# A change to a kernel

A Trainium2 kernel in raw Bass. Each change is traced through the code before it is run; then its result is given, and at the end why.

## The inputs

From the reference program:

~~~python
D_MODEL = 1024
BATCH = 1
SEQ = 256
DEPTH = 2
N_MIXERS = 2
N_DIFF = (DEPTH + 1) // 2
N_RET = DEPTH // 2
DA_HEADS = 8
DA_HEAD_DIM = 64
DA_V_DIM = 2 * DA_HEAD_DIM
Q_BLOCK = 128
RET_HEADS = 4
RET_DK = 256
RET_DV = 512
RET_CHUNK = 128
N_EXPERTS = 64
TOP_K = 8
N_GROUPS = 8
TOPK_GROUPS = 4
EXPERT_FF = 256
SHARED_FF = 256
ROUTED_SCALE = 2.5
DISPATCH_BLOCK = 128
EPS = 1e-6
kernel_name = "hybrid_diffattn_retnet_moe_adaln"
_drawn_inputs = setup_inputs
def setup_inputs(seed: int = 0) -> dict:
    key = jax.random.key(seed)
    ks = jax.random.split(key, 25)
    D, F, SF, E = D_MODEL, EXPERT_FF, SHARED_FF, N_EXPERTS
    nrm = lambda k, shape, s: jax.random.normal(k, shape, jnp.float32) * s
    gain = lambda k, shape: 1.0 + 0.02 * jax.random.normal(k, shape, jnp.float32)
    ret_in = 2 * RET_HEADS * RET_DK + 2 * RET_HEADS * RET_DV
    return {
        "x": nrm(ks[0], (BATCH, SEQ, D), 1.0),
        "c": nrm(ks[1], (BATCH, D), 1.0),
        "norm_mix": gain(ks[2], (DEPTH, D)),
        "norm_ffn": gain(ks[3], (DEPTH, D)),
        "ada_w": nrm(ks[4], (DEPTH, D, 6 * D), 0.5 * D ** -0.5),
        "ada_b": nrm(ks[5], (DEPTH, 6 * D), 0.02),
        "da_w_in": nrm(ks[6], (N_DIFF, D, 6 * DA_HEADS * DA_HEAD_DIM), D ** -0.5),
        "da_w_out": nrm(ks[7], (N_DIFF, DA_HEADS * DA_V_DIM, D), (DA_HEADS * DA_V_DIM) ** -0.5),
        "da_lq1": nrm(ks[8], (N_DIFF, DA_HEAD_DIM), 0.1),
        "da_lk1": nrm(ks[9], (N_DIFF, DA_HEAD_DIM), 0.1),
        "da_lq2": nrm(ks[10], (N_DIFF, DA_HEAD_DIM), 0.1),
        "da_lk2": nrm(ks[11], (N_DIFF, DA_HEAD_DIM), 0.1),
        "da_subln": gain(ks[12], (N_DIFF, DA_V_DIM)),
        "ret_w_in": nrm(ks[13], (N_RET, D, ret_in), D ** -0.5),
        "ret_w_out": nrm(ks[14], (N_RET, RET_HEADS * RET_DV, D), (RET_HEADS * RET_DV) ** -0.5),
        "ret_gn": gain(ks[15], (N_RET, RET_HEADS * RET_DV)),
        "router_w": nrm(ks[16], (DEPTH, D, E), D ** -0.5),
        "router_b": nrm(ks[17], (DEPTH, E), 0.01),
        "exp_w1": nrm(ks[18], (DEPTH, E, D, F), D ** -0.5),
        "exp_w3": nrm(ks[19], (DEPTH, E, D, F), D ** -0.5),
        "exp_w2": nrm(ks[20], (DEPTH, E, F, D), F ** -0.5),
        "sh_w1": nrm(ks[21], (DEPTH, D, SF), D ** -0.5),
        "sh_w3": nrm(ks[22], (DEPTH, D, SF), D ** -0.5),
        "sh_w2": nrm(ks[23], (DEPTH, SF, D), SF ** -0.5),
        "final_norm": gain(ks[24], (D,)),
    }
def setup_inputs(seed=0):
    import zlib
    import numpy as np
    out = dict(_drawn_inputs(seed))
    spreads = {}
    factors = {'da_lk1': 4.382, 'da_lq2': 4.776, 'ret_gn': 6.727, 'final_norm': 2.847}
    for name, (base, spread) in spreads.items():
        noise = np.random.default_rng([zlib.crc32(name.encode()), seed]).standard_normal(out[name].shape)
        drawn = base * np.exp(spread * noise) if base else spread * noise
        out[name] = __import__('jax').numpy.asarray(drawn.astype(out[name].dtype))
    for name, factor in factors.items():
        out[name] = (out[name] * factor).astype(out[name].dtype)
    return out
~~~

## The kernel

This version passes the check below. Parts that the changes do not touch are left out, as marked.

~~~python
import math
from contextlib import ExitStack
import concourse.bass as bass
from concourse import mybir
F32 = mybir.dt.float32
BF16 = mybir.dt.bfloat16
F32R = mybir.dt.float32r
I32 = mybir.dt.int32
ALU = mybir.AluOpType
ACT = mybir.ActivationFunctionType
AX_X = mybir.AxisListType.X
P = 128
# ... lines 13 to 15 left out
SLOTS = 64
# ... lines 17 to 24 left out
MIX0 = [kind * 4 + part for part in range(4) for kind in range(3)]
# ... lines 26 to 42 left out
def trunk(nc, x, c, norm_mix, norm_ffn, ada_w, ada_b, da_w_in, da_w_out, da_lq1, da_lk1, da_lq2, da_lk2,
          da_subln, ret_w_in, ret_w_out, ret_gn, router_w, router_b, exp_w1, exp_w3, exp_w2,
          sh_w1, sh_w3, sh_w2, final_norm, out):
    _, T, D = x.shape
    TC, KD = T // P, D // P
# ... lines 48 to 51 left out
    NH = D // 512
# ... lines 53 to 59 left out
    with ExitStack() as ctx:
# ... lines 61 to 69 left out
        X = sb("X", [P, TC, D])
# ... lines 71 to 77 left out
        arena, arena_r = sb2("arena", 12288)
        ident = sb("ident", [P, P])
        upper = sb("upper", [P, P], BF16)
        ones = sb("ones", [P, P], BF16)
        ident16 = sb("ident16", [P, P], BF16)
# ... lines 83 to 89 left out
        before = sb("before", [P, GROUPS, GROUPS])
# ... lines 91 to 108 left out
        banks = [ctx.enter_context(nc.psum_tensor(f"bank{i}", [P, 512], F32)) for i in range(8)]
        mod_dram = nc.dram_tensor("mod_dram", [DEPTH, 6, D], F32, kind="Internal").ap()
# ... lines 111 to 143 left out
        first_high = (mods_r[:, 3 * D:5 * D], HH_r[:, 0:2 * D], arena_r[:, 10240:12288])
        def high_of(key):
            kind, l, i = key
            return first_high[i] if (kind, l) == ("mix_in", 1) and i < 3 else high[kind, l][i % 2]
        rw_hi = arena_r[:, 8192:9216].rearrange("p (k m) -> p k m", k=KD)
        rw_lo = arena_r[:, 9216:10240].rearrange("p (k m) -> p k m", k=KD)
        da_junk = mods[:, 5 * D + 256:5 * D + 512].rearrange("p (b d) -> p b d", b=2)
        ret_junk = mods[:, 5 * D:5 * D + 256].bitcast(BF16)
        parts = arena[:, 0:3072].bitcast(BF16).rearrange("p (c r d) -> p c r d", c=TC, r=3)
        xg = arena[:, 8832:9856].rearrange("p (k n) -> p k n", k=KD)
        y = arena_r[:, 3072:5120].rearrange("p (r d) -> p r d", r=2)
        S = arena_r[:, 5120:5376]
        Pg = arena[:, 5376:5504].bitcast(BF16).rearrange("p (c n) -> p c n", c=TC)
# ... lines 157 to 163 stand in the diff
        wsel_of = arena[:, 5680:5686].bitcast(BF16)
        keys = arena[0:E, 5504:5568]
        above = arena[0:E, 5568:5632]
        at_rank = arena[0:E, 5632:5664].bitcast(BF16)
        key_own = arena[0:E, 5664:5665]
        rank_own = arena[0:E, 5665:5666]
        count_own = arena[0:E, 5666:5667].bitcast(BF16)
        expert_at = arena[0:1, 5504:5568].bitcast(I32)
        limits = arena[0:1, 7808:8032].rearrange("a (i y m) -> a i y m", y=2, m=7)
        limits_row = arena[0:1, 7808:8032].rearrange("a (q m) -> a q m", m=7)
        over = arena[0:1, 7552:7776].rearrange("a (q m) -> a q m", m=7)
        wrest = arena[:, 7808:7936].rearrange("p (c e) -> p c e", c=TC)
        scoreT = arena[:, 6784:7040]
        w_slot = arena[:, 10208:10209]
# ... lines 178 to 219 left out
        scored, s_ready, exp_done, a_ready, a_turned, aT_ready, pv_done, o_ready = (
            sem(n) for n in ("scored", "s_ready", "exp_done", "a_ready", "a_turned", "aT_ready", "pv_done", "o_ready"))
        o_meansq, o_root, o_normed, o_turned, oT_unused = (
            sem(n) for n in ("o_meansq", "o_root", "o_normed", "o_turned", "oT_ready"))
        o_sumsq = sem("o_sumsq")
        lam_sums, lam_exp = sem("lam_sums"), sem("lam_exp")
        decay_arg, decay_exp, decay_ready = sem("decay_arg"), sem("decay_exp"), sem("decay_ready")
        out_done, first_rows_out, x_new = sem("out_done"), sem("first_rows_out"), sem("x_new")
        part_hi, rest_ready, part_mid, parts_ready = (sem(n) for n in ("part_hi", "rest_ready", "part_mid", "parts_ready"))
        scoresT_ready, weights_ready = sem("scoresT_ready"), sem("weights_ready")
        logits_done, scores_ready, chosen_ready, ranks_done, route_ready = (
            sem(n) for n in ("logits_done", "scores_ready", "chosen_ready", "ranks_done", "route_ready"))
# ... lines 232 to 238 stand in the diff
        routed_done = sem("routed_done")
        dve_step = sem("dve_step")
        written = sem("written")
        def tile_src(key):
            kind, l, i = key
            if kind == "ada":
                s, q = i // 4, i % 4
                return ada_w[l].rearrange("(p k) n -> p k n", k=KD)[:, 2 * q:2 * q + 2, s * D:(s + 1) * D]
            if kind == "mix_in":
                w, at = (da_w_in[0], MIX0[i]) if l == 0 else (ret_w_in[0], i)
                return w.rearrange("(p k) n -> p k n", k=KD)[:, :, at * 256:(at + 1) * 256]
            if kind == "mix_out":
# ... lines 251 to 270 left out
        proj0_bank = {i: banks[7 * (n % 2)] for n, (kind, i) in enumerate(turns) if kind == "proj"}
        proj1_bank = {i: banks[3 + ((i + 3) % 4 if i < 16 else (i + 1) % 2)] for i in range(24)}
        ada_bank = {k: banks[7 * (n % 2)] for n, (kind, k) in enumerate(turns) if kind == "ada"}
# ... lines 274 to 289 left out
        def _(sp):
# ... lines 291 to 307 left out
            def pair_used(l, t, q):
                if t == 0:
                    passes_of(l, q)
                if t in (0, 4):
                    sp.wait_ge(U[l]["up_done" if t == 0 else "down1"], sp.snap(units[l], min_val=1, max_val=255))
# ... lines 313 to 362 left out
        def _(pool):
# ... lines 364 to 377 left out
            step(nc.gpsimd.memset(ident[:, :], 0.0))
            step(nc.gpsimd.affine_select(out=ident[:, :], in_=ident[:, :], compare_op=ALU.not_equal, fill=1.0, base=0,
# ... lines 380 to 384 left out
            nc.gpsimd.tensor_copy(ident16[:, :], ident[:, :])
# ... lines 386 to 395 left out
            for first, last, rank0 in BIG_RANKS:
                nc.gpsimd.iota(rank_at[:, first:last, 0:2], pattern=[[2, last - first], [1, 2]], base=rank0, channel_multiplier=0,
# ... lines 398 to 465 left out
            for l in range(DEPTH):
# ... lines 467 to 476 left out
                if l == 1:
                    pool.wait_ge(x_new, 6)
                    pool.dma_start(gains[:, 4, :], final_norm.rearrange("(a d) -> a d", a=1).broadcast_to([P, D])
                                   ).then_inc(last_gain, 16)
                pool.wait_ge(route_ready, l + 1)
                unit = pool.alloc_register(f"pool_unit{l}")
                pool.reg_mov(unit, 0)
                with pool.Fori(0, STEPS) as it:
                    for kind in range(2):
                        n = pool.value_load(npass[0:1, bass.ds(it * 2 + kind, 1)], min_val=1, max_val=(4, 8)[kind])
                        pair = [pool.value_load(expert_at[0:1, bass.ds(it * 4 + 2 * kind + j, 1)], min_val=0, max_val=E - 1)
                                for j in range(2)]
# ... lines 489 to 494 stand in the diff
                                    pass_base.rearrange("p a b -> p (a b)")[:, bass.ds(i * TC + 4 * TC * kind, TC)], ALU.add)
                            ins.then_inc(u["cols_ready"], 1)
                            pool.wait_ge(weights_ready, l + 1)
                            for j in range(2):
                                nc.gpsimd.tensor_copy(wsel_of[:, 6 * j:6 * j + 6], wparts_of[:, bass.ds(pair[j] * 6, 6)])
                            pool.wait_ge(u["cols_ready"], g + 1)
                            pool.reg_add(unit, unit, 1)
                            for j in range(2):
                                for tc in range(TC):
                                    m = TC * j + tc
                                    if kind == 0:
                                        ins = nc.gpsimd.tensor_scalar(Pg[:, tc, SLOTS * j:SLOTS * (j + 1)], slot_no[:, :],
                                                                      rk[:, m:m + 1], None, ALU.is_equal)
                                    else:
                                        ins = nc.gpsimd.tensor_scalar(
                                            Pg[:, tc, :].rearrange("p (b j s) -> p j b s", b=2, j=2)[:, j],
                                            slot_no[:, 0:SLOTS // 2].unsqueeze(1).to_broadcast([P, 2, SLOTS // 2]),
                                            rk[:, m:m + 1], None, ALU.is_equal)
                            ins.then_inc(u["onehot_ready"], 1)
                if l == 0:
                    pool.wait_ge(routed_done, 2)
# ... lines 516 to 529 left out
        def _(act):
# ... lines 531 to 537 left out
            def load_root_table():
                nc.scalar.activation(lexp[:, 0:1], ident[:, 0:1], ACT.Sqrt)
# ... lines 540 to 555 left out
            def evict_hT():
# ... lines 557 to 566 left out
                def round_high(m):
# ... lines 568 to 571 left out
                    nc.scalar.copy(hT_hi[:, 2 * m:2 * m + 2, :], hT_full[:, 2 * m:2 * m + 2, :]).then_inc(hT_rounded, 1)
# ... lines 573 to 581 left out
            def round_w(*key):
                if key in split:
                    arrived(act, where[key])
                    nc.scalar.copy(high_of(key), slot(where[key])).then_inc(w_hi, 1)
# ... lines 586 to 594 left out
            def evict_proj(dst, func=None):
# ... lines 596 to 598 left out
                if func is None:
                    nc.scalar.copy(dst, src).then_inc(proj_out, 1)
# ... lines 601 to 608 left out
            def round_rw(l):
                act.wait_ge(late_consts_in, 16 * 5)
                act.wait_ge(rows_stored, 192)
                nc.scalar.copy(rw_hi, rw[:, :, :]).then_inc(rw_rounded, 1)
            def moe(l):
                norm_stats()
                round_w("shared", l, 1)
                nc.scalar.activation(lexp[:, 0:1], ident[:, 0:1], ACT.Sigmoid)
                release_ada(7 if l == 0 else 9)
                evict_hT()
                def part_high(tc):
                    nc.scalar.copy(parts[:, tc, 0, :], h[:, tc, :]).then_inc(part_hi, 1)
# ... lines 621 to 624 left out
                nc.scalar.activation(lexp[:, 0:1], ident[:, 0:1], ACT.Silu)
                act.wait_ge(sh_up, l + 1)
                nc.scalar.activation(sg, banks[0][:, :], ACT.Silu).then_inc(sh_silu, 1)
                release(2)
                for tc in range(TC):
                    act.wait_ge(rest_ready, TC * l + tc + 1)
                    nc.scalar.copy(parts[:, tc, 1, :], h[:, tc, :]).then_inc(part_mid, 1)
# ... lines 632 to 635 left out
                unit = act.alloc_register(f"act_unit{l}")
                act.reg_mov(unit, 0)
                with act.Fori(0, STEPS) as it:
                    for kind in range(2):
                        n = act.value_load(npass[0:1, bass.ds(it * 2 + kind, 1)], min_val=1, max_val=(4, 8)[kind])
                        F = (256, P)[kind]
                        with act.Fori(0, n):
                            g = act.snap(unit, min_val=0, max_val=254)
                            act.wait_ge(u["gathered"], g * 2 + 1)
                            for k in range(4):
                                to, got = xg[:, k, :], banks[2][:, P * k:P * k + P]
                                if kind == 1:
                                    to = to.rearrange("p (b n) -> p b n", b=2)
# ... lines 649 to 661 stand in the diff
                            act.reg_add(unit, unit, 1)
            def evict_aT(n):
                act.wait_ge(a_turned, n + 1)
                W = P * (1 + n % 2)
                nc.scalar.copy(da_aT[:, n % 2, 0:1 + n % 2, :], banks[5 + n % 2][:, 0:W].rearrange("p (b q) -> p b q", q=P)
                               ).then_inc(aT_ready, 1)
            def square_o(n):
                act.wait_ge(o_ready, n + 1)
                if n >= 2:
                    act.wait_ge(o_sumsq, n - 1)
                nc.scalar.activation(da_junk[:, n % 2, :], da_o[:, n % 2, n // 2, :], ACT.Square,
                                     accum_out=ss[:, DA_HEADS * (n % 2) + n // 2:DA_HEADS * (n % 2) + n // 2 + 1]
                                     ).then_inc(o_sumsq, 1)
# ... lines 675 to 685 left out
            def exps(n):
                W = P * (1 + n % 2)
# ... lines 688 to 728 left out
            def round_oT(m):
                act.wait_ge(oT_full, m + 1)
                nc.scalar.copy(da_oT[:, 512 * m:512 * m + 512], oT_full_at[0][:, 512 * m:512 * m + 512]).then_inc(oT_hi, 1)
# ... lines 732 to 768 left out
            nc.scalar.copy(raw2_1, ada_bank[8][:, 0:256]).then_inc(bank_rows_read, 1)
# ... lines 770 to 783 left out
            def keep_head(hd):
                for qb in range(TC):
# ... lines 786 to 790 left out
                    nc.scalar.copy(ret_o[:, qb, hd, :], banks[5 + qb][:, :]).then_inc(o_ready, 1)
            def round_yT(hd):
                act.wait_ge(oT_full, 4 + 4 * (hd + 1))
                nc.scalar.copy(ret_yT[:, :, hd, :], oT_full_at[1][:, 1024 * hd:1024 * hd + 1024].rearrange("p (c d) -> p c d", c=2)
# ... lines 795 to 833 left out
        def _(pe):
# ... lines 835 to 846 left out
            def turn_h():
                for tc in range(TC):
                    pe.wait_ge(h_ready, TC * norms[0] + tc + 1)
                    for m in range(4):
                        for kk in range(2):
                            ins = nc.tensor.transpose(
                                banks[m][:, T * kk + P * tc:T * kk + P * tc + P],
                                h[:, tc, P * (2 * m + kk):P * (2 * m + kk + 1)], ident[:, :])
# ... lines 855 to 860 left out
            def product(out, a, b, first, last):
                for i, (x1, x2) in enumerate(((0, 0), (0, 1), (1, 0))):
                    ins = nc.tensor.matmul(out, a[x1], b[x2], start=(first and i == 0), stop=(last and i == 2),
                                           skip_group_check=True)
# ... lines 865 to 888 left out
            def mix_out(l, i, tiles, src):
# ... lines 890 to 896 left out
                for b, tc in blocks:
                    for hf in range(NH):
                        ins = product(banks[4 + NH * tc + hf][:, :], src(2 * i + b, tc),
                                      [w[:, b, 512 * hf:512 * hf + 512] for w in ws], i == 0 and b == 0,
# ... lines 901 to 909 left out
            def moe(l):
# ... lines 911 to 920 left out
                for i in range(2):
                    if i == 0:
                        pe.wait_ge(scoresT_ready, l + 1)
                        for tc in range(TC):
                            ins = nc.tensor.transpose(banks[2][:, T + P * tc:T + P * tc + P], scoreT[:, P * tc:P * tc + P],
                                                      ident[:, :])
# ... lines 927 to 946 left out
                                             ).then_inc(experts_placed, 1)
                        for k in range(KD):
                            ins = product(banks[i][:, 256 * b:256 * b + 256], [w[:, k, b, :] for w in ws],
                                          [x[:, k, :] for x in hTs], k == 0, k == KD - 1)
                ins.then_inc(sh_up, 1)
                pe.wait_ge(sh_ready, l + 1)
                arrived(pe, where["shared", l, 2])
                w = tile_out(where["shared", l, 2])
                for tc in range(TC):
                    for hf in range(NH):
                        for b in range(2):
                            ins = nc.tensor.matmul(banks[4 + NH * tc + hf][:, :], shT[:, b, P * tc:P * tc + P],
                                                   w[:, b, 512 * hf:512 * hf + 512], start=(b == 0), stop=False,
# ... lines 960 to 971 stand in the diff
                unit = pe.alloc_register(f"pe_unit{l}")
                pe.reg_mov(unit, 0)
                def step_of(it, nth):
                    for kind in range(2):
                        p = 2 * nth + kind
                        t0 = MOE0[l] + 6 * (p - p // 3)
                        if p % 3 < 2:
                            w13 = [ring[(t0 + 2 * j) % RING // 2][:, :] for j in range(2)]
                            w2 = [slot(t0 + 4 + j) for j in range(2)]
                        else:
                            w13, w2 = third_w13, third[4:6]
                        w13 = [w.rearrange("p (w k n) -> p k w n", w=2, k=KD) for w in w13]
                        w2 = [w.rearrange("p (b n) -> p b n", b=2) for w in w2]
                        lanes = [(0, 0), (0, 1)] if kind == 0 else [(0, 0), (0, 1), (1, 0), (1, 1)]
                        W = P // len(lanes)
# ... lines 987 to 990 left out
                                pe.wait_ge(third_in[t], it * 32 + 16 * (10 * l + p // 3 + 1))
                        n = pe.value_load(npass[0:1, bass.ds(it * 6 + p, 1)], min_val=1, max_val=(4, 8)[kind])
                        with pe.Fori(0, n):
                            g = pe.snap(unit, min_val=0, max_val=254)
                            pe.wait_ge(u["onehot_ready"], g + 1)
                            for half in range(2):
                                if half == 1:
                                    pe.wait_ge(u["bank0_read"], g + 1)
                                for kk in range(4):
                                    for tc in range(TC):
                                        for r in range(3):
                                            ins = nc.tensor.matmul(
                                                banks[2 - 2 * half][:, P * kk:P * kk + 2 * W],
# ... lines 1004 to 1021 stand in the diff
                                        arrived_now(2 * j + 1)
                                    if kind == 0:
                                        ins = nc.tensor.matmul(banks[1][W * i:W * i + W, :], xg[:, k, W * i:W * i + W],
                                                               w13[j][:, k, :, :], start=(k == 0), stop=(k == KD - 1))
                                    else:
                                        ins = nc.tensor.matmul(banks[1][W * i:W * i + W, 0:256], xg[:, k, W * i:W * i + W],
# ... lines 1028 to 1043 stand in the diff
                                            ins = nc.tensor.matmul(banks[hf][W * j:W * j + W, :], ehT[:, b, W * j:W * j + W],
                                                                   w2[j][:, b, 512 * hf:512 * hf + 512], start=(b == 0), stop=(b == 1))
                                else:
                                    for i, (b, j) in enumerate(lanes):
                                        if hf == 0 and b == 0:
                                            arrived_now(4 + j)
                                        ins = nc.tensor.matmul(banks[hf][W * i:W * i + W, :], ehT[:, 0, W * i:W * i + W],
                                                               w2[j][:, b, 512 * hf:512 * hf + 512], start=True, stop=True,
                                                               tile_position=(0, W * i))
                                ins.then_inc(u["down0" if hf == 0 else "down1"], 1)
                            pe.reg_add(unit, unit, 1)
                with pe.Fori(0, STEPS // 3) as it:
                    for r in range(3):
                        step_of(it, r)
                step_of(STEPS // 3, 0)
                total = pe.snap(unit, min_val=PAIRS, max_val=255)
# ... lines 1060 to 1067 stand in the diff
            turn_h()
            ada(0, 1, banks[4][:, 256:512])
            pe.wait_ge(row0_ready, 2)
            for s in range(2):
                for k in range(KD):
                    for q in range(4):
                        ins = nc.tensor.matmul(banks[5][32 * q:32 * q + 32, KD * s + k:KD * s + k + 1],
                                               mrow0[:, s, k:256:KD], ident[:, 32 * q:32 * q + 1], start=True, stop=True)
            ins.then_inc(rows0_turned, 1)
            def bank_read(n):
                if n >= 0:
                    kind, i = turns[n]
                    pe.wait_ge(proj_out if kind == "proj" else bank_rows_read, i + 1)
# ... lines 1081 to 1100 left out
            def turn_a(n):
# ... lines 1102 to 1104 left out
                for kb in range(1 + n % 2):
                    ins = nc.tensor.transpose(banks[5 + n % 2][:, P * kb:P * kb + P], da_a[:, n % 2, P * kb:P * kb + P], ident[:, :])
# ... lines 1107 to 1156 left out
            def turn_o(m):
                for hh in range(2):
                    for tc in range(TC):
                        ins = nc.tensor.transpose(oT_bank[m][:, T * hh + P * tc:T * hh + P * tc + P], da_o[:, tc, 2 * m + hh, :],
                                                  ident[:, :])
# ... lines 1162 to 1216 left out
            def ret_turn(hd):
                for half in range(2):
# ... lines 1219 to 1221 left out
                    for j in range(2):
                        d = P * (2 * half + j)
                        for tc in range(TC):
                            ins = nc.tensor.transpose(yT_bank[n][:, T * j + P * tc:T * j + P * tc + P],
                                                      ret_o[:, tc, hd, d:d + P], ident[:, :])
# ... lines 1227 to 1262 left out
        def _(dve):
# ... lines 1264 to 1272 left out
            def norm_root(last=False):
                n = norms[0]
                for tc in range(TC):
                    dve.wait_ge(root, TC * n + tc + 1)
                    step(nc.vector.reciprocal(rs[:, tc:tc + 1], rs[:, tc:tc + 1]))
                    if last:
                        nc.vector.scalar_tensor_tensor(out=h[:, tc, :], in0=X[:, tc, :], scalar=rs[:, tc:tc + 1],
                                                       in1=gains[:, 4, :], op0=ALU.mult, op1=ALU.mult).then_inc(h_ready, 1)
                    else:
                        nc.vector.tensor_scalar(h[:, tc, :].rearrange("t (k p) -> t k p", k=KD),
                                                X[:, tc, :].rearrange("t (p k) -> t k p", k=KD), rs[:, tc:tc + 1], None, ALU.mult
# ... lines 1284 to 1289 left out
            def evict_hT():
                n = norms[0] - 1
                def evict(m):
                    dve.wait_ge(h_turned, 4 * n + m + 1)
                    for kk in range(2):
                        k = 2 * m + kk
                        ins = nc.vector.tensor_scalar(hT_full[:, k, :], banks[m][:, T * kk:T * kk + T],
                                                      mod_T[:, n // 2, 3 * (n % 2) + 1, k:k + 1],
                                                      mod_T[:, n // 2, 3 * (n % 2), k:k + 1], ALU.mult, ALU.add)
# ... lines 1299 to 1312 left out
            def update_x(gate, done):
                for tc in range(TC):
                    dve.wait_ge(*done[tc])
                    for hf in range(NH):
                        ins = nc.vector.tensor_tensor(h[:, tc, 512 * hf:512 * hf + 512], banks[4 + NH * tc + hf][:, :],
                                                      gains[:, gate, 512 * hf:512 * hf + 512], ALU.mult)
# ... lines 1319 to 1323 left out
            def moe(l):
# ... lines 1325 to 1348 left out
                for tc in range(TC):
                    ins = nc.vector.tensor_tensor(cmp2[:, tc, :, :], cmp2[:, tc, :, :], before[:, :, :], ALU.mult)
# ... lines 1351 to 1353 left out
                step(nc.vector.tensor_scalar(grank, grank, TOPG - 0.5, -FAR, ALU.is_gt, ALU.mult))
# ... lines 1355 to 1366 left out
                dve.wait_ge(ranks_done, l + 1)
                nc.vector.scalar_tensor_tensor(out=choice, in0=banks[3][:, 0:TC * E].rearrange("p (c e) -> p c e", c=TC),
                                               scalar=1.0, in1=chosen, op0=ALU.add, op1=ALU.mult)
                nc.vector.scalar_tensor_tensor(out=key_own, in0=banks[3][0:E, 3 * E:3 * E + 1], scalar=float(E), in1=key_col[:, :],
                                               op0=ALU.mult, op1=ALU.add)
                nc.vector.tensor_copy(count_own[:, 0:1], banks[3][0:E, 3 * E:3 * E + 1])
                step(nc.vector.scalar_tensor_tensor(out=keys, in0=banks[3][0:E, 2 * E:3 * E], scalar=float(E), in1=key_row[:, :],
                                                    op0=ALU.mult, op1=ALU.add))
                step(nc.vector.tensor_scalar(above, keys, key_own, None, ALU.is_gt))
                step(nc.vector.tensor_reduce(rank_own, above, AX_X, ALU.add))
                nc.vector.tensor_scalar(at_rank, rank_at.rearrange("e i m -> e (i m)"), rank_own, None, ALU.is_equal
                                        ).then_inc(at_rank_ready, 1)
                nc.vector.tensor_scalar(rank.rearrange("p e c -> p c e"), choice, -1.0, None, ALU.add)
# ... lines 1380 to 1385 stand in the diff
                step(nc.vector.tensor_reduce(wsum, masked, AX_X, ALU.add))
                step(nc.vector.reciprocal(winv, wsum))
                for tc in range(TC):
                    ins = nc.vector.tensor_scalar(weight[:, tc, :], masked[:, tc, :], winv[:, tc:tc + 1], ROUTED_SCALE,
                                                  ALU.mult, ALU.mult)
                step(ins)
                dve.wait_ge(experts_placed, l + 1)
                nc.vector.tensor_copy(expert_at, banks[3][0:1, 4 * E:5 * E])
                step(nc.vector.tensor_copy(count_at, banks[3][0:1, 5 * E:6 * E]))
                pairs = count_at.rearrange("a (q j) -> a j q", j=2)
                step(nc.vector.tensor_tensor(cmax, pairs[:, 0, :], pairs[:, 1, :], ALU.max))
                dve.wait_ge(limits_ready, l + 1)
                step(nc.vector.tensor_tensor(over, cmax.unsqueeze(2).to_broadcast([1, PAIRS, 7]), limits_row, ALU.is_gt))
# ... lines 1399 to 1403 left out
                nc.vector.tensor_tensor(shT, sg.rearrange("p (b t) -> p b t", b=2),
                                        banks[1][:, :].rearrange("p (b t) -> p b t", b=2), ALU.mult).then_inc(sh_ready, 1)
# ... lines 1406 to 1412 left out
                unit = dve.alloc_register(f"dve_unit{l}")
                dve.reg_mov(unit, 0)
                with dve.Fori(0, STEPS) as it:
                    for kind in range(2):
                        n = dve.value_load(npass[0:1, bass.ds(it * 2 + kind, 1)], min_val=1, max_val=(4, 8)[kind])
                        F, W = (256, P)[kind], (SLOTS, SLOTS // 2)[kind]
                        with dve.Fori(0, n):
                            g = dve.snap(unit, min_val=0, max_val=254)
                            dve.wait_ge(u["gathered"], g * 2 + 2)
                            for k in range(4, KD):
                                to, got = xg[:, k, :], banks[0][:, P * (k - 4):P * (k - 4) + P]
                                if kind == 1:
                                    to = to.rearrange("p (b n) -> p b n", b=2)
# ... lines 1426 to 1434 stand in the diff
                                                              AX_X, ALU.add)
# ... lines 1436 to 1450 stand in the diff
                                dve.wait_ge(u["y_hi"], g * 2 + hf + 1)
                                nc.vector.tensor_tensor(y[:, 1, 512 * hf:512 * hf + 512], banks[hf][:, :],
                                                        y[:, 0, 512 * hf:512 * hf + 512], ALU.subtract
                                                        ).then_inc(u[f"bank{hf}_read"], 1)
                            dve.reg_add(unit, unit, 1)
                dve.wait_ge(gates_in, (32, 48)[l])
                update_x(5, ((routed_done, 2 * l + 1), (routed_done, 2 * l + 2)))
            norm_root()
            dve.wait_ge(rows0_in, 16 * 8)
            dve.wait_ge(ada_done, 2)
            step(nc.vector.tensor_tensor(mrow0[:, 1, :], banks[4][:, 256:512], brow0[:, 1, :], ALU.add))
            nc.vector.scalar_tensor_tensor(out=mrow0[:, 1, :], in0=mrow0[:, 1, :], scalar=1.0, in1=nrow0[:, 0, :],
                                           op0=ALU.add, op1=ALU.mult).then_inc(row0_ready, 1)
# ... lines 1464 to 1468 left out
            def later_rows(k):
# ... lines 1470 to 1483 left out
                if sec % 3 == 1:
                    gain = nrowA[:, 0, :] if l == 0 else nrowB[:, sec // 3, :]
                    nc.vector.scalar_tensor_tensor(out=row, in0=row, scalar=1.0, in1=gain,
                                                   op0=ALU.add, op1=ALU.mult).then_inc(rows_ready, 1)
# ... lines 1488 to 1491 left out
            step(nc.vector.tensor_tensor(lprod, lvec[:, 0:4:2, :], lvec[:, 1:4:2, :], ALU.mult))
            nc.vector.tensor_reduce(lsum[:, :], lprod, AX_X, ALU.add).then_inc(lam_sums, 1)
            nc.vector.tensor_scalar(subs[:, :], subg[:, :], 1.0 - LAM_INIT, None, ALU.mult)
# ... lines 1495 to 1497 left out
            def finish_a(n):
                W = P * (1 + n % 2)
                dve.wait_ge(exp_done, 2 * n + 2)
                step(nc.vector.reciprocal(soft[:, 2, n, :], soft[:, 1, n, :]))
                step(nc.vector.tensor_tensor(soft[:, 2, n, 1:2], soft[:, 2, n, 1:2], nlam[:, :], ALU.mult))
                if n >= 2:
                    dve.wait_ge(a_turned, n - 1)
                step(nc.vector.tensor_scalar(da_a[:, n % 2, 0:W], da_s[:, n % 2, 0, 0:W], soft[:, 2, n, 0:1], None, ALU.mult))
                nc.vector.scalar_tensor_tensor(out=da_a[:, n % 2, 0:W], in0=da_s[:, n % 2, 1, 0:W], scalar=soft[:, 2, n, 1:2],
                                               in1=da_a[:, n % 2, 0:W], op0=ALU.mult, op1=ALU.add).then_inc(a_ready, 1)
# ... lines 1508 to 1510 left out
            def mask_scores(n):
                hd, qb = n // 2, n % 2
                W = P * (1 + qb)
# ... lines 1514 to 1518 left out
                for m in range(2):
                    ins = nc.vector.scalar_tensor_tensor(out=sn[:, m, :], in0=dist[:, T - W:T], scalar=-8.0 * slope,
                                                         in1=banks[1 + 2 * (n % 2) + m][:, 0:W], op0=ALU.mult, op1=ALU.add)
                step(ins)
                step(nc.vector.tensor_reduce(soft[:, 0, n, :], sn, AX_X, ALU.max))
                nc.vector.tensor_scalar(soft[:, 0, n, :], soft[:, 0, n, :], -0.125, None, ALU.mult).then_inc(s_ready, 1)
# ... lines 1525 to 1554 left out
            def mean_squares(some, items):
                dve.wait_ge(o_sumsq, items)
                nc.vector.tensor_scalar(some(ss), some(ss), 1.0 / P, EPS, ALU.mult, ALU.add).then_inc(o_meansq, 1)
            def normalize_o(some, heads, nth):
                dve.wait_ge(o_root, nth)
                step(nc.vector.reciprocal(some(rs), some(rs)))
                for tc in range(TC):
                    o = da_o[:, tc, heads, :]
                    ins = nc.vector.tensor_tensor(o, o, some(rs)[:, tc, :].unsqueeze(2).to_broadcast([P, o.shape[1], P]), ALU.mult)
# ... lines 1564 to 1597 left out
            def mask_ret(hd):
# ... lines 1599 to 1601 left out
                nc.vector.scalar_tensor_tensor(out=ret_s[:, 0:T], in0=banks[0][:, 0:T], scalar=RET_DK ** -0.5,
                                               in1=decay[:, hd, :], op0=ALU.mult, op1=ALU.mult)
                nc.vector.scalar_tensor_tensor(out=ret_s[:, T:T + P], in0=banks[0][:, T:T + P], scalar=RET_DK ** -0.5,
                                               in1=decay[:, hd, 0:P], op0=ALU.mult, op1=ALU.mult).then_inc(s_ready, 1)
            def gated_yT(hd):
                dve.wait_ge(proj_out, 28 + 2 * hd + 2)
                for ch in range(4 * hd, 4 * hd + 4):
                    dve.wait_ge(o_turned, 4 + ch // 2 + 1)
                    nc.vector.scalar_tensor_tensor(out=oT_full_at[1][:, T * ch:T * ch + T],
                                                   in0=yT_bank[ch // 2][:, T * (ch % 2):T * (ch % 2) + T],
                                                   scalar=gn[:, ch:ch + 1], in1=ret_sg[:, ch, :], op0=ALU.mult, op1=ALU.mult
# ... lines 1613 to 1628 left out
            nc.vector.tensor_scalar(ss[:, 0:8], ss[:, 0:8], 1.0 / 512, EPS, ALU.mult, ALU.add).then_inc(o_meansq, 1)
# ... lines 1630 to 1632 left out
            for n in range(2 * RET_HEADS):
                ins = nc.vector.tensor_scalar(ret_o[:, n % 2, n // 2, :], ret_o[:, n % 2, n // 2, :], rs[:, n:n + 1], None, ALU.mult)
# ... lines 1635 to 1657 left out
            norm_root(last=True)
# ... lines 1659 to 1662 left out
def kernel(**inputs):
# ... lines 1664 to 1669 left out
    for name in _INS:
        a = _np.ascontiguousarray(inputs[name])
        arrays[f"in_{name}_dram"] = a
        args.append(nc.dram_tensor(f"in_{name}_dram", a.shape, _mybir.dt.from_np(a.dtype), kind="ExternalInput").ap())
    for i, (shape, dtype) in enumerate(_OUTS):
        dt = _mybir.dt.from_np(_np.dtype(dtype))
        args.append(nc.dram_tensor(f"out_{i}_dram", shape, dt, kind="ExternalOutput").ap())
# ... lines 1677 to 1680 left out
~~~

## The check

Each version is built for the chip and then run in the instruction-level simulator with its race detector on. The run must end, and the outputs must be finite and agree with the reference within bounds. A version can fail by a data race, a semaphore race, a deadlock, NaN or inf, wrong values, a read of memory that it has not written, or a refusal by the build. The simulator fills memory that was never written with NaN and refuses most reads of bytes that still belong to an earlier tile.

## Change 1, to the kernel above

~~~diff
--- before.py
+++ after.py
@@ -157,7 +157,7 @@
         sg = arena[:, 5760:6272]
         eh = arena[:, 6272:6528].rearrange("p (b n) -> p b n", b=2)
         ehT = arena[:, 6528:6784].rearrange("p (b n) -> p b n", b=2)
-        marks = arena[:, 10210:10212]
+        marks = arena[:, 10210:10213]
         wparts = arena[:, 9888:10080].bitcast(BF16).rearrange("p (e c r) -> p c e r", c=TC, r=3)
         wparts_of = arena[:, 9888:10080].bitcast(BF16)
         wsel = arena[:, 5680:5686].bitcast(BF16).rearrange("p (j c r) -> p c j r", c=TC, r=3)
@@ -232,7 +232,7 @@
         at_rank_ready, experts_placed, limits_ready = (sem(n) for n in ("at_rank_ready", "experts_placed", "limits_ready"))
         sh_up, sh_silu, sh_ready, sh_down = (sem(n) for n in ("sh_up", "sh_silu", "sh_ready", "sh_down"))
         U = [{n: sem(f"{n}{l}") for n in (
-            "cols_ready", "onehot_ready", "gathered", "xg_lo", "xg_hi", "S_turned", "w_ready", "up_done", "silu_done",
+            "cols_ready", "onehot_ready", "gathered", "xg_lo", "xg_hi", "w_turned", "S_turned", "w_ready", "up_done", "silu_done",
             "eh_ready", "eh_turned", "ehT_ready", "combined", "S_ready", "down0", "down1", "y_hi", "bank0_read",
             "bank1_read")}
             for l in range(DEPTH)]
@@ -489,6 +489,7 @@
                         with pool.Fori(0, n) as i:
                             g = pool.snap(unit, min_val=0, max_val=254)
                             pool.wait_ge(u["S_turned"], g + 1)
+                            pool.wait_ge(u["w_turned"], g + 1)
                             for j in range(2):
                                 ins = nc.gpsimd.tensor_tensor(
                                     rk[:, TC * j:TC * j + TC], rank.rearrange("p e c -> p (e c)")[:, bass.ds(pair[j] * TC, TC)],
@@ -649,13 +650,12 @@
                                     got = banks[2][:, P * k:P * k + SLOTS].unsqueeze(1).to_broadcast([P, 2, SLOTS])
                                 ins = nc.scalar.activation(to, got, ACT.Identity,
                                                            scale=mod_T[:, l, 4, k:k + 1], bias=mod_T[:, l, 3, k:k + 1])
-                                if k % 2:
-                                    ins.then_inc(u["xg_lo"], 1)
+                                ins.then_inc(u["xg_lo"], 1)
                             act.wait_ge(u["up_done"], g + 1)
                             nc.scalar.activation(sg[:, 0:F], banks[1][:, 0:F], ACT.Silu).then_inc(u["silu_done"], 1)
-                            act.wait_ge(u["eh_turned"], g + 1)
-                            nc.scalar.copy(ehT[:, 0:F // P, :], banks[2][:, 0:F].rearrange("p (b n) -> p b n", n=P)
-                                           ).then_inc(u["ehT_ready"], 1)
+                            for b in range(2 - kind):
+                                act.wait_ge(u["eh_turned"], g * 2 + 1 + kind + b)
+                                nc.scalar.copy(ehT[:, b, :], banks[2 - b][:, 0:P]).then_inc(u["ehT_ready"], 1 + kind)
                             for hf in range(NH):
                                 act.wait_ge(u[f"down{hf}"], g + 1)
                                 nc.scalar.copy(y[:, 0, 512 * hf:512 * hf + 512], banks[hf][:, :]).then_inc(u["y_hi"], 1)
@@ -960,12 +960,11 @@
                                                    skip_group_check=True)
                 ins.then_inc(sh_down, 1)
                 u = U[l]
-                def combine(tc, last=False):
-                    for hf in range(NH):
-                        for r in range(2):
-                            ins = nc.tensor.matmul(banks[4 + NH * tc + hf][:, :], S[:, P * tc:P * tc + P],
-                                                   y[:, r, 512 * hf:512 * hf + 512], start=False, stop=(last and r == 1),
-                                                   skip_group_check=True)
+                def combine(tc, hf, last=False):
+                    for r in range(2):
+                        ins = nc.tensor.matmul(banks[4 + NH * tc + hf][:, :], S[:, P * tc:P * tc + P],
+                                               y[:, r, 512 * hf:512 * hf + 512], start=False, stop=(last and r == 1),
+                                               skip_group_check=True)
                     return ins
                 pe.wait_ge(parts_ready, l + 1)
                 pe.wait_ge(route_ready, l + 1)
@@ -1004,18 +1003,24 @@
                                                 parts[:, tc, r, P * (4 * half + kk):P * (4 * half + kk + 1)],
                                                 Pg[:, tc, 0:2 * W], start=(tc == 0 and r == 0), stop=(tc == TC - 1 and r == 2))
                                 ins.then_inc(u["gathered"], 1)
+                            def turn_S():
+                                for tc in range(TC):
+                                    ins = nc.tensor.matmul(banks[3][:, P * tc:P * tc + P], Pg[:, tc, :], ident16[:, :],
+                                                           start=True, stop=True)
+                                ins.then_inc(u["S_turned"], 1)
+                            def turn_eh(b):
+                                pe.wait_ge(u["eh_ready"], g * 2 + 1 + kind + b)
+                                nc.tensor.transpose(banks[2 - b][:, 0:P], eh[:, b, :], ident[:, :]).then_inc(u["eh_turned"], 1 + kind)
                             pe.wait_ge(u["S_ready"], g + 1)
-                            for tc in range(TC):
-                                nc.tensor.matmul(banks[3][:, P * tc:P * tc + P], Pg[:, tc, :], ident16[:, :],
-                                                 start=True, stop=True)
+                            if kind == 1:
+                                turn_S()
                             for tc in range(TC):
                                 ins = nc.tensor.matmul(banks[3][:, T:T + 6], Pg[:, tc, :], wsel[:, tc, :, :],
                                                        start=(tc == 0), stop=(tc == TC - 1))
-                            ins.then_inc(u["S_turned"], 1)
+                            ins.then_inc(u["w_turned"], 1)
                             pe.wait_ge(u["bank1_read"], g + 1)
                             for k in range(KD):
-                                if k % 2 == 0:
-                                    pe.wait_ge(u["xg_lo" if k < 4 else "xg_hi"], g * 2 + k // 2 % 2 + 1)
+                                pe.wait_ge(u["xg_lo" if k < 4 else "xg_hi"], g * 4 + k % 4 + 1)
                                 for i, (b, j) in enumerate(lanes):
                                     if k == 0 and b == 0:
                                         arrived_now(2 * j)
@@ -1028,16 +1033,23 @@
                                                                w13[j].rearrange("p k w (n b) -> p k b w n", b=2)[:, k, b],
                                                                start=(k == 0), stop=(k == KD - 1), tile_position=(0, W * i))
                             ins.then_inc(u["up_done"], 1)
-                            combine(0)
-                            pe.wait_ge(u["eh_ready"], g + 1)
-                            for b in range(2 - kind):
-                                ins = nc.tensor.transpose(banks[2][:, P * b:P * b + P], eh[:, b, :], ident[:, :])
-                            ins.then_inc(u["eh_turned"], 1)
-                            combine(1).then_inc(u["combined"], 1)
-                            pe.wait_ge(u["ehT_ready"], g + 1)
+                            if kind == 0:
+                                pe.wait_ge(u["w_ready"], g + 1)
+                                turn_S()
+                            combine(0, 0)
+                            combine(0, 1)
+                            turn_eh(0)
+                            combine(1, 0)
+                            if kind == 0:
+                                turn_eh(1)
+                            combine(1, 1).then_inc(u["combined"], 1)
+                            if kind == 1:
+                                pe.wait_ge(u["ehT_ready"], g * 2 + 2)
                             for hf in range(NH):
                                 if kind == 0:
                                     for b in range(2):
+                                        if hf == 0:
+                                            pe.wait_ge(u["ehT_ready"], g * 2 + 1 + b)
                                         for j in range(2):
                                             if hf == 0 and b == 0:
                                                 arrived_now(4 + j)
@@ -1060,8 +1072,9 @@
                 pe.wait_ge(u["S_ready"], total + 1)
                 pe.wait_ge(u["bank0_read"], total + 1)
                 pe.wait_ge(u["bank1_read"], total + 1)
-                combine(0, last=True).then_inc(routed_done, 1)
-                combine(1, last=True).then_inc(routed_done, 1)
+                for tc in range(TC):
+                    combine(tc, 0, last=True)
+                    combine(tc, 1, last=True).then_inc(routed_done, 1)
             pe.wait_ge(cb_ready, 1)
             ada(0, 0, banks[4][:, 0:256])
             pe.wait_ge(pool_consts, 1)
@@ -1380,6 +1393,7 @@
                 u = U[l]
                 nc.vector.memset(S.bitcast(F32), 0.0).then_inc(u["S_ready"], 1)
                 nc.vector.memset(w_slot, 0.0).then_inc(u["S_turned"], 1)
+                nc.vector.memset(marks[:, 2:3], 0.0).then_inc(u["w_turned"], 1)
                 nc.vector.memset(marks[:, 0:1], 0.0).then_inc(u["bank0_read"], 1)
                 nc.vector.memset(marks[:, 1:2], 0.0).then_inc(u["bank1_read"], 1)
                 step(nc.vector.tensor_tensor(masked, score, chosen, ALU.mult))
@@ -1426,9 +1440,8 @@
                                     got = banks[0][:, P * (k - 4):P * (k - 4) + SLOTS].unsqueeze(1).to_broadcast([P, 2, SLOTS])
                                 ins = nc.vector.tensor_scalar(to, got, mod_T[:, l, 4, k:k + 1], mod_T[:, l, 3, k:k + 1],
                                                               ALU.mult, ALU.add)
-                                if k % 2:
-                                    ins.then_inc(u["xg_hi"], 1)
-                            dve.wait_ge(u["S_turned"], g + 2)
+                                ins.then_inc(u["xg_hi"], 1)
+                            dve.wait_ge(u["w_turned"], g + 2)
                             for i in range(P // W):
                                 j = i % 2
                                 ins = nc.vector.tensor_reduce(w_slot[W * i:W * i + W, :], banks[3][W * i:W * i + W, T + 3 * j:T + 3 * j + 3],
@@ -1436,15 +1449,10 @@
                             ins.then_inc(u["w_ready"], 1)
                             dve.wait_ge(u["w_ready"], g + 1)
                             dve.wait_ge(u["silu_done"], g + 1)
-                            if kind == 0:
-                                ins = nc.vector.scalar_tensor_tensor(out=eh.rearrange("p b n -> p n b"),
-                                                                     in0=banks[1][:, F:2 * F].rearrange("p (n b) -> p n b", b=2),
-                                                                     scalar=w_slot, in1=sg[:, 0:F].rearrange("p (n b) -> p n b", b=2),
-                                                                     op0=ALU.mult, op1=ALU.mult)
-                            else:
-                                ins = nc.vector.scalar_tensor_tensor(out=eh[:, 0, :], in0=banks[1][:, F:2 * F], scalar=w_slot,
-                                                                     in1=sg[:, 0:F], op0=ALU.mult, op1=ALU.mult)
-                            ins.then_inc(u["eh_ready"], 1)
+                            for b in range(2 - kind):
+                                nc.vector.scalar_tensor_tensor(out=eh[:, b, :], in0=banks[1][:, F + b:2 * F:2 - kind], scalar=w_slot,
+                                                               in1=sg[:, b:F:2 - kind], op0=ALU.mult, op1=ALU.mult
+                                                               ).then_inc(u["eh_ready"], 1 + kind)
                             dve.wait_ge(u["combined"], g + 1)
                             nc.vector.tensor_copy(S, banks[3][:, 0:T]).then_inc(u["S_ready"], 1)
                             for hf in range(NH):
~~~

### Trace

1. Hunks in order.
 - `marks` grows from 2 to 3 columns (arena 10210:10213).
 - The per-layer semaphore `w_turned` is added.
 - Pool also waits `w_turned` >= g+1.
 - ACT increments `xg_lo` once per k. It copies `ehT` in one or two parts from `banks[2 - b]`, with increments of 1+kind.
 - PE `combine` is split by `hf`.
 - PE moves the `S` turn after the up products for kind 0. It waits for xg per k, and `turn_eh(1)` goes to bank 1.
 - The final combines are looped.
 - DVE adds a memset of `marks[:, 2:3]`.
 - DVE increments `xg_hi` per k, waits `w_turned`, and writes `eh` in 2-kind parts.

2. Pool and `Pg`, `wsel`. Can Pool overwrite them while PE still reads?
 - At g=0 it waits for `S_turned` >= 1 and `w_turned` >= 1, both supplied by DVE memsets. PE cannot add to either until `onehot_ready` >= 1, which Pool gives only after both waits. So no other increment can meet the first wait.
 - At g=1 both must be 2, meaning pass 0's turn and its weight product are complete.
 - For kind 0 the turn is the last reader of `Pg`, and for kind 1 the weight product is. Both are covered, and the gathers precede both. The Trainium skill (TensorE) says MATMULs complete in program order.
 - `wsel` is read only by the weight product, which `w_turned` covers. Closed.

3. Bank 3, kind 0, pass g.
 - PE waits `S_ready` >= g+1, so the previous `tensor_copy(S, banks[3]...)` is done. It then writes columns 256:262 and increments `w_turned` to g+2.
 - DVE waits for g+2, reduces from bank 3 and increments `w_ready` to g+1. PE waits `pe.wait_ge(u["w_ready"], g + 1)` before `turn_S()`. Without that wait the turn would collide with the reduce in the bank; the wait closes it.
 - The turn's start flag clears bits in bank 3, but the weight accumulation has already been finished and read.
 - Kind 1 turns first and then forms the weights, both before `w_turned`, so the DVE reduce finds PE finished with the bank.
 - DVE's copy of `S` waits `combined` >= g+1. That increment sits on `combine(1, 1)`, after the turn in either kind. `S` in SBUF therefore remains the previous pass's during all four combines, paired with the previous `y`.

4. Does the new PE wait on `w_ready` form a cycle? DVE reaches the reduce after the `xg_hi` copies, which need only `gathered` = 2g+2, and then `w_turned` = g+2. PE has issued both before the up products. ACT supplies `xg_lo` from `gathered` alone. The wait ends. Pool's later start in kind 0 waits only on PE progress. No cycle.

5. xg counts.
 - At g=0, ACT makes `xg_lo` 1,2,3,4 for k=0..3, and PE waits g*4+k%4+1 = 1,2,3,4. DVE makes `xg_hi` 1..4 for k=4..7, with the same waits.
 - At g=17 the waits are 69..72 after 68 earlier increments. At g=254, the bound, the last is 1020. An increment now follows every k in both kinds, so kind does not matter.
 - While these copies read banks 2 and 0, PE writes banks 1 and 3 only. By the end of up, all eight copies are finished, so bank 2 is free for `turn_eh(0)` and bank 0 for the down products.

6. `eh` operands.
 - Kind 0: F=256. b=0 takes bank columns 256,258,...,510 and b=1 takes 257,...,511, 128 each. `sg` gives 0:256:2 and 1:256:2, also 128 each. This equals the old `(n b)` split.
 - Kind 1: 128:256 with step 1, and `sg[:, 0:128]`.
 - One input is in PSUM, one in SBUF, with a pointer scalar in SBUF and the output in SBUF. That is legal on VectorE.

7. Does `turn_eh(1)` into bank 1 destroy values or collide?
 - It waits for `eh_ready` >= 2g+2. The second `scalar_tensor_tensor` gives that on completion, and it is the last DVE reader of the up result. The ACT Silu read ended earlier, since DVE waited `silu_done`.
 - `turn_eh(0)` at 2g+1 may run while DVE still reads bank 1, but it writes bank 2. It reads `eh[:, 0]` while DVE writes `eh[:, 1]`, disjoint bytes.
 - Kind 1 increments by 2 and waits 2g+2. Mixed kinds keep 2 per pass.

8. ACT copies and down products.
 - Kind 0: `eh_turned` 2g+1 lets ACT read bank 2, and 2g+2 lets it read bank 1. PE's down for hf=0, b=0 waits `ehT_ready` 2g+1, reads `ehT[:, 0]` and writes bank 0, while ACT may still read bank 1 and write `ehT[:, 1]`. Different bank, different bytes.
 - b=1 waits 2g+2. hf=1 writes bank 1 only after that, so ACT's read of bank 1 is over.
 - Kind 1: one turn adding 2, ACT waits 2g+2 and adds 2, and PE waits 2g+2. Balanced.

9. Reuse in pass g+1.
 - Gather half 0 writes bank 2 after PE has waited for both `ehT` copies. Half 1 writes bank 0 after `bank0_read` g+2.
 - Up writes bank 1 after `bank1_read` g+2.
 - ACT rewrites `ehT` only after passing `down0` and `down1`. DVE rewrites `eh` only after `combined` g+1, which follows both transposes in PE order.
 - ACT rewrites `sg` after `eh_turned` 2g+2, hence after both DVE reads. Closed.

10. `combine`. The pairs (0,0),(0,1),(1,0),(1,1) cover banks 4..7 once each, with start False, so other banks' turns do not disturb their bits. ACT overwrites `y[:, 0]` only after `down0`, which follows the combines. The last loop increments `routed_done` after bank 5 and after bank 7, two per layer. `update_x` waits 2l+1 for tc 0 and 2l+2 for tc 1. Correct.

11. `marks[:, 2:3]` is arena column 10212. Printed views: `wparts` ends at 10080, `w_slot` at 10209 and `first_high` starts at 10240. `rw_lo` spans it, but it already spans columns 10210 and 10211, and the memset follows `dve.wait_ge(ranks_done, l + 1)`, after the router products. Views in lines 178 to 219 are left out, so nothing is concluded from them. Nothing reads the mark. The two extra semaphores cannot be totalled from the printed lines against the 256 on the core, of which some are reserved.

12. Weighing. No printed count or bank order fails. The riskiest new access is the transpose of `eh[:, 1]` into bank 1, closed by `eh_ready` 2g+2 before it and `ehT_ready` 2g+2 before the hf=1 down product. Second is the late `S` turn, closed by `w_ready`. What remains is an unseen view at column 10212 or the semaphore total. The forecast is a pass.

Verdict before the run: it passes the check (chance of passing: 88 in 100).

### Result

The version passed the check. It also gave the right result on a Trainium2 chip.

## Why change 1 passed

A near version failed with a data race:

~~~text
PsumBankConflict: PSUM bank conflict (core 0): DVE READ(bank3) and the earlier PE WRITE(bank3) both use PSUM bank 3, partitions 0-31, and nothing orders them: the earlier instruction is PE instruction #1461 and engine DVE is only synchronized with PE instructions through #1459.
Prior Instruction I-4238 :  PE Matmult out=[dt.float32@bank3_set+128:[[512, 128], [1, 128]]] in=[dt.bfloat16@ident16_set:[[128, 128], [1, 128]], dt.bfloat16@arena_set+10880:[[24576, 128], [1, 128]]] start_tensor_calc=True stop_tensor_calc=True tile_size=(128, 128) tile_position=(0, 0)  update:S[S_turned0]++1
[cut]
~~~

From that version to this one (the hunks that bear on the fault; one other is left out):

~~~diff
--- before.py
+++ after.py
@@ -490,4 +490,5 @@
                             g = pool.snap(unit, min_val=0, max_val=254)
                             pool.wait_ge(u["S_turned"], g + 1)
+                            pool.wait_ge(u["w_turned"], g + 1)
                             for j in range(2):
                                 ins = nc.gpsimd.tensor_tensor(
@@ -1003,9 +1004,4 @@
                                                 Pg[:, tc, 0:2 * W], start=(tc == 0 and r == 0), stop=(tc == TC - 1 and r == 2))
                                 ins.then_inc(u["gathered"], 1)
-                            pe.wait_ge(u["S_ready"], g + 1)
-                            for tc in range(TC):
-                                ins = nc.tensor.matmul(banks[3][:, T:T + 6], Pg[:, tc, :], wsel[:, tc, :, :],
-                                                       start=(tc == 0), stop=(tc == TC - 1))
-                            ins.then_inc(u["w_turned"], 1)
                             def turn_S():
                                 for tc in range(TC):
@@ -1016,6 +1012,11 @@
                                 pe.wait_ge(u["eh_ready"], g * 2 + 1 + kind + b)
                                 nc.tensor.transpose(banks[2 - b][:, 0:P], eh[:, b, :], ident[:, :]).then_inc(u["eh_turned"], 1 + kind)
+                            pe.wait_ge(u["S_ready"], g + 1)
                             if kind == 1:
                                 turn_S()
+                            for tc in range(TC):
+                                ins = nc.tensor.matmul(banks[3][:, T:T + 6], Pg[:, tc, :], wsel[:, tc, :, :],
+                                                       start=(tc == 0), stop=(tc == TC - 1))
+                            ins.then_inc(u["w_turned"], 1)
                             pe.wait_ge(u["bank1_read"], g + 1)
                             for k in range(KD):
@@ -1393,4 +1394,5 @@
                 nc.vector.memset(S.bitcast(F32), 0.0).then_inc(u["S_ready"], 1)
                 nc.vector.memset(w_slot, 0.0).then_inc(u["S_turned"], 1)
+                nc.vector.memset(marks[:, 2:3], 0.0).then_inc(u["w_turned"], 1)
                 nc.vector.memset(marks[:, 0:1], 0.0).then_inc(u["bank0_read"], 1)
                 nc.vector.memset(marks[:, 1:2], 0.0).then_inc(u["bank1_read"], 1)
@@ -1440,5 +1442,5 @@
                                                               ALU.mult, ALU.add)
                                 ins.then_inc(u["xg_hi"], 1)
-                            dve.wait_ge(u["w_turned"], g + 1)
+                            dve.wait_ge(u["w_turned"], g + 2)
                             for i in range(P // W):
                                 j = i % 2
~~~

The late `S` turn and the DVE reduce share bank 3, and this was the easiest place to break. DVE reads `banks[3][..., T + 3 * j:...]` after waiting only for `w_turned`, so every PE write to that bank must either precede that increment or wait for the reduce.

For kind 1 the version calls `turn_S()` first and puts `w_turned` on the later weight product. For kind 0 the turn comes after `pe.wait_ge(u["w_ready"], g + 1)`.

The near version issued the weight product first, with `w_turned` on it, then turned `S` for kind 1 with no wait. The message fits: PE #1461 is a bank-3 write updating `S_turned0`, while DVE is synchronized only through #1459. #1459 is likely the weight product, and the DVE read is likely the `tensor_reduce`.

Disjoint columns do not help. The rule, from the message and the Trainium skill's PSUM page, is that two engines must be ordered per bank and 32-partition quadrant.

The swap makes the weight product the last reader of `Pg` in kind 1, after `S_turned`. Pool's added `w_turned` wait protects it. The `marks[:, 2:3]` memset seeds that semaphore, so DVE's wait becomes `g + 2`.

The trace in hindsight. The forecast was right. Step 3 decided it: it tied both orders of turn and weight product to the DVE reduce, and step 2 covered Pool's reuse of `Pg` and `wsel`. One sentence of step 5 is false: PE does not write only banks 1 and 3 while the xg copies run. `gathered` 2g+1 lets ACT copy from bank 2 while PE may still gather the second half into bank 0. That is harmless, because the two banks differ and DVE reads bank 0 only after `gathered` 2g+2. The other steps hold. Recounted: `xg` waits 69 to 72 at g=17 and 1020 last at g=254; `w_turned` g+2 with the seed; two `eh_ready` and two `ehT_ready` per pass for either kind. Step 11 left open the views in lines not printed and the semaphore total. The build and the passing run settle the total and, for the simulator's checks, column 10212; the right result on the chip supports the latter for that run.

To carry over. When a PSUM product is moved ahead of or behind another in the same bank, check that the semaphore its reader on another engine waits for sits on the last PE write there, or that later writes wait for the reader. Then recheck which semaphore covers the last read of the shared SBUF operand.
